# A change to a kernel

A Trainium2 kernel in Tile. Each change is traced through the code before it is run; then its result is given, and at the end why.

## The inputs

From the reference program:

~~~python
D_MODEL = 1024
BATCH = 1
SEQ = 512
DEPTH = 2
GRID_W = 64
CTX_LEN = 256
HEAD_DIM = 64
ROPE_FREQS = HEAD_DIM // 4
ROPE_THETA = 10000.0
Q_BLOCK = 128
EPS = 1e-6
ATTN_SCALE = HEAD_DIM ** -0.5
FOURIER_GROUP_DIM = 64
FOURIER_GROUPS = (3 * D_MODEL // 8) // FOURIER_GROUP_DIM
FOURIER_WIDTH = FOURIER_GROUPS * FOURIER_GROUP_DIM
DIFF_HEADS = D_MODEL // 256
DIFF_QK_WIDTH = DIFF_HEADS * 2 * HEAD_DIM
DIFF_V_DIM = 2 * HEAD_DIM
DIFF_V_WIDTH = DIFF_HEADS * DIFF_V_DIM
GQA_Q_HEADS = D_MODEL // 128
GQA_GROUP = 4
GQA_KV_HEADS = GQA_Q_HEADS // GQA_GROUP
GQA_Q_WIDTH = GQA_Q_HEADS * HEAD_DIM
GQA_KV_WIDTH = GQA_KV_HEADS * HEAD_DIM
CONV_WIDTH = 3 * D_MODEL // 8
CONV_KERNEL = 31
N_BRANCHES = 4
D_FF = 4 * D_MODEL
N_MOD = 6
KV_SIZES = (DIFF_QK_WIDTH, DIFF_V_WIDTH, GQA_KV_WIDTH, GQA_KV_WIDTH)
REST_SIZES = (FOURIER_WIDTH, DIFF_QK_WIDTH, GQA_Q_WIDTH, 2 * CONV_WIDTH, N_BRANCHES * D_MODEL)
KV_COLS = sum(KV_SIZES)
IN_COLS = KV_COLS + sum(REST_SIZES)
def setup_inputs(seed=0):
    out = dict(first_inputs(seed))
    for name, value in second_inputs(seed + 1).items():
        if name != "x":
            out[name + "_2"] = value
    return out
def setup_inputs(seed=0):
    import zlib
    import numpy as np
    out = dict(_drawn_inputs(seed))
    spreads = {}
    factors = {'g_pre_mix': 5.258,
     'g_post_mix': 5.6,
     'g_pre_mlp': 5.24,
     'g_post_mlp': 5.543,
     'q_norm': 8.0,
     'k_norm': 8.0,
     'diff_lambda': 6.058,
     'diff_subln': 8.0,
     'conv_dw_bias': 8.0,
     'conv_ln_g': 8.0,
     'conv_ln_b': 8.0,
     'norm_g_2': 3.197,
     'mla_q_a_norm_2': 8.0,
     'mla_kv_a_norm_2': 8.0,
     'mla_q_norm_2': 8.0,
     'mla_k_norm_2': 8.0,
     'swa_q_norm_2': 8.0,
     'swa_k_norm_2': 8.0,
     'swa_sinks_2': 200.0}
    for name, (base, spread) in spreads.items():
        noise = np.random.default_rng([zlib.crc32(name.encode()), seed]).standard_normal(out[name].shape)
        drawn = base * np.exp(spread * noise) if base else spread * noise
        out[name] = __import__('jax').numpy.asarray(drawn.astype(out[name].dtype))
    for name, factor in factors.items():
        out[name] = (out[name] * factor).astype(out[name].dtype)
    return out
~~~

## The kernel

This version passes the check below. Parts that the changes do not touch are left out, as marked.

~~~python
import itertools
import math
from collections import deque
from contextlib import ExitStack, contextmanager
import numpy as np
import concourse.bass as bass
import concourse.tile as tile
from concourse import mybir
from concourse._compat import with_exitstack
F32 = mybir.dt.float32
F32R = mybir.dt.float32r
BF16 = mybir.dt.bfloat16
# ... lines 13 to 20 left out
SEQ = 512
CTX = 256
# ... lines 23 to 72 left out
class Net:
    def __init__(self, ctx, tc, I, out):
        self.tc, self.nc, self.I, self.out = tc, tc.nc, I, out
        self.V, self.A, self.G, self.P = tc.nc.vector, tc.nc.scalar, tc.nc.gpsimd, tc.nc.tensor
        pool = lambda **k: ctx.enter_context(tc.tile_pool(**k))
        self.cp = pool(name="cp", bufs=1)
        self.wp = pool(name="wp", bufs=1)
        self.hp = pool(name="hp", bufs=8)
        self.dr = pool(name="dr", bufs=1, space=DRAM)
        self.nd = 0
    def mark(self, name):
        pass
    def dma(self, out, in_):
        self.nc.sync.dma_start(out=out, in_=in_)
    def split(self, hi, lo, src):
        self.A.copy(out=hi, in_=src)
        self.V.tensor_tensor(out=lo, in0=src, in1=hi.bitcast(F32), op=ALU.subtract)
    def split_by(self, hi, lo, src, g):
        self.A.activation(out=hi, in_=src, func=AF.Copy, scale=g)
        self.V.scalar_tensor_tensor(out=lo, in0=src, scalar=g, in1=hi.bitcast(F32), op0=ALU.mult, op1=ALU.subtract)
    def raw(self, shape, name="raw"):
        return self.wp.tile(shape, F32, tag="wr", name=name, bufs=NR)
    def wpiece(self, segs, nk, cols):
        raw = self.raw([128, nk, cols])
        for ap, off, n in segs:
            self.dma(raw[:, :, off:off + n], ap)
        h = self.wp.tile([128, nk, cols], F32R, tag="wh", name="wh", bufs=NW)
        l = self.wp.tile([128, nk, cols], F32R, tag="wl", name="wl", bufs=NW)
        self.split(h, l, raw)
        return h, l
    def mm3(self, out, items, first=True, last=True):
        n = len(items)
        mm = self.P.matmul
        for k, (lh, ll, rh, rl) in enumerate(items):
            mm(out=out, lhsT=lh, rhs=rh, start=first and k == 0, stop=False)
            mm(out=out, lhsT=lh, rhs=rl, start=False, stop=False)
            mm(out=out, lhsT=ll, rhs=rh, start=False, stop=last and k == n - 1)
    def mmps(self, cols=512, tag="mm"):
        return self.ps.tile([128, cols], F32, tag=tag, name=tag, bufs=self.pbufs[tag])
    @contextmanager
    def phase(self, name, **pbufs):
        with self.tc.tile_pool(name=name, bufs=1, reuse_waits="tile") as p, \
                self.tc.tile_pool(name="ps" + name, bufs=1, space=PSUM, reuse_waits="tile") as ps:
# ... lines 116 to 130 left out
    def weave(self, tasks, fills, depth):
        tasks, fills = deque(tasks), deque(fills)
        mt, ft = sum(t[2] for t in tasks), sum(f[1] for f in fills)
        md = fd = 0.0
        done, active = set(), []
        while tasks or active:
            while tasks and len(active) < depth and not set(tasks[0][3]) - done:
                active.append(tasks.popleft())
            assert active
            for t in list(active):
                if next(t[0], self) is self:
                    active.remove(t)
                    done.add(t[4])
                    continue
                md += t[2] / t[1]
                while fills and fd + fills[0][1] / 2 <= md * ft / mt:
                    f, c = fills.popleft()
                    fd += c
                    f()
        for f, _ in fills:
            f()
    def wview(self, w):
        return w.rearrange("(k p) f -> p k f", p=128)
    def dtile(self, shape, name):
        self.nd += 1
        nm = f"{name}{self.nd}"
        return self.dr.tile(shape, F32, tag=nm, name=nm)
    def consts(self):
        cp, I = self.cp, self.I
# ... lines 160 to 166 left out
        at = 0
# ... lines 168 to 186 left out
        self.V.tensor_copy(out=self.pc, in_=tp)
# ... lines 188 to 191 left out
        cp, I = self.c1, self.I
# ... lines 193 to 195 left out
        self.A.activation(out=t, in_=x, func=AF.Tanh, scale=0.5)
        self.V.scalar_tensor_tensor(out=t, in0=t, scalar=1.0, in1=x, op0=ALU.add, op1=ALU.mult)
        self.cst = cp.tile([128, 8, 32], F32, name="cst")
        self.V.memset(self.cst, 0.0)
        self.V.tensor_scalar(out=self.cst[:, :, 0:2], in0=t.rearrange("p (v k) -> p k v", v=2), scalar1=0.5, scalar2=None,
                             op0=ALU.mult)
# ... lines 202 to 208 left out
        self.V.tensor_copy(out=self.bcol, in_=tp)
    def setup2(self):
        cp, I = self.c1, self.I
# ... lines 212 to 229 left out
        pool, bufs = self.wm
# ... lines 231 to 255 left out
        pool, bufs = self.wm
        mr = pool.tile([128, 512], F32, tag="wm", name="mrow", bufs=bufs)
        self.A.copy(out=mr, in_=ps)
        return mr
    def mods_end(self, l, ch, mr, tag):
        I = self.I
        kind, half = ch // 2, ch % 2
# ... lines 263 to 278 left out
    def mods_gain(self, l, which, half):
        o = self.pc_off["g_pre_mix" if which == 0 else "g_pre_mlp"] + l * 8 + half * 4
        ks = slice(half * 4, half * 4 + 4)
        gv = self.pc[:, o:o + 4].unsqueeze(2).to_broadcast([128, 4, 2])
        self.V.scalar_tensor_tensor(out=self.modG[l][:, which, ks], in0=self.modc[l][:, 2 * which + 1, ks], scalar=1.0,
                                    in1=gv, op0=ALU.add, op1=ALU.mult)
# ... lines 285 to 287 left out
        cp, I, V, A = self.c1, self.I, self.V, self.A
# ... lines 289 to 294 left out
        V.tensor_scalar(out=self.qg, in0=qn, scalar1=0.125, scalar2=None, op0=ALU.mult)
# ... lines 296 to 310 left out
        V.tensor_tensor(out=lt[:, 4:6], in0=l4[:, :, 0], in1=l4[:, :, 1], op=ALU.mult)
        s2 = cp.tile([128, 2], F32, tag="ls", name="ls")
        V.tensor_reduce(out=s2, in_=lt[:, 4:6], axis=AX.X, op=ALU.add)
        A.activation(out=s2, in_=s2, func=AF.Exp)
        n = cp.tile([128, 1], F32, name=f"nlam{l}")
        V.tensor_scalar(out=n, in0=s2[:, 1:2], scalar1=s2[:, 0:1], scalar2=-lam_init, op0=ALU.subtract, op1=ALU.add)
        self.nlam[l] = n
        sb = cp.tile([128, 1], F32, name=f"sub{l}")
        V.tensor_scalar(out=sb, in0=self.col("diff_subln", l, 0, 1), scalar1=1.0 - lam_init, scalar2=None, op0=ALU.mult)
        self.sub[l] = sb
    def new_hT(self, pool, T, tag):
        gs = [[pool.tile([128, 4, T], F32R, tag=f"{tag}{p}", name=f"{tag}{p}", bufs=2) for _ in range(2)] for p in "hl"]
        return [[g[k // 4][:, k % 4] for k in range(KD)] for g in gs] + gs
    def norm_tile(self, pool, x, G, S, hT, t):
        A, V = self.A, self.V
        self.unit_rms(pool, x)
        ts = slice(t * 128, t * 128 + 128)
        for kk in range(2):
            tp = self.mmps(512, "tp")
            for q in range(4):
                self.transpose(tp[:, q * 128:q * 128 + 128], x[kk][:, q * 128:q * 128 + 128])
            f = x[kk].rearrange("p (k c) -> p k c", k=4)
            for q in range(4):
                k = 4 * kk + q
                src = tp[:, q * 128:q * 128 + 128]
                if S is None:
                    A.activation(out=f[:, q], in_=src, func=AF.Copy, scale=G(k))
                else:
                    A.activation(out=f[:, q], in_=src, func=AF.Identity, scale=G(k), bias=S(k))
            self.split(hT[2][kk][:, :, ts], hT[3][kk][:, :, ts], f)
# ... lines 341 to 348 left out
    def hview(self, tt, k):
        hT, t = (self.hx, tt) if tt < 4 else (self.hc, tt - 4)
        ts = slice(t * 128, t * 128 + 128)
        return hT[0][k][:, ts], hT[1][k][:, ts]
    def proj_nat(self, pieces, tt, c0, c1):
        ps = self.mmps(512)
# ... lines 355 to 359 left out
    def nat_pieces(self, wv, segs, nk=2):
# ... lines 361 to 378 left out
        for T, t0, yd in streams:
# ... lines 380 to 413 left out
        V = self.V
        t1 = ap.tile([128, n * 64], F32, tag="rt1", name="rt1", bufs=1)
        t2 = ap.tile([128, n * 64], F32, tag="rt2", name="rt2", bufs=1)
        V.tensor_tensor(out=t1.rearrange("p (s d) -> p s d", d=64), in0=src.rearrange("p (s d) -> p s d", d=64),
                        in1=cos.unsqueeze(1).to_broadcast([128, n, 64]), op=ALU.mult)
# ... lines 419 to 431 left out
    def put_k(self, U, tt, src):
        ks = slice(tt * 128, tt * 128 + 128)
# ... lines 434 to 436 left out
        V, A = self.V, self.A
        isq = tt < 4 or full
        c0 = 0 if isq else 128
        ps = self.proj_nat(pieces, tt, c0, 384)
# ... lines 441 to 461 left out
        self.A.activation(out=sq[:, :n * 64], in_=src, func=AF.Square)
        ss = ap.tile([128, 4], F32, tag="ss", name="ss", bufs=4)
        self.V.tensor_reduce(out=ss[:, :n], in_=sq[:, :n * 64].rearrange("p (h d) -> p h d", d=64), axis=AX.X, op=ALU.add)
# ... lines 465 to 467 left out
        V, A = self.V, self.A
        ps = self.proj_nat(pieces, tt, 0, 256)
# ... lines 470 to 486 left out
        V = self.V
        ps = self.proj_nat(pieces, tt, 0, 256)
# ... lines 489 to 508 left out
    def scores(self, q, k, k0, K, b):
        S = self.ps.tile([128, 1024], F32, tag="S", name="S", bufs=self.pbufs["S"])
# ... lines 511 to 518 left out
        self.V.tensor_reduce(out=st[:, 0:1], in_=S[:, :K], axis=AX.X, op=ALU.max, negate=True)
        E = ap.tile([128, 768], F32, tag="E", name="E", bufs=self.nE)
        self.A.activation(out=E[:, :K], in_=S[:, :K], func=AF.Exp, bias=st[:, 0:1], accum_out=st[:, 1:2])
        return E, st
    def p_transposed(self, ap, E, nkt, dst):
        for i in range((nkt + 2) // 3):
# ... lines 525 to 528 left out
            hi, lo = dst(i, n)
            self.split(hi, lo, tp[:, :n * 128].rearrange("p (k c) -> p k c", k=n))
    def attn_diff(self, ap, l, U, tt, yst):
        self.mark("adiff")
        V, A = self.V, self.A
# ... lines 534 to 538 left out
        V.reciprocal(out=r[:, 0:1], in_=s0[:, 1:2])
        V.reciprocal(out=r[:, 1:2], in_=s1[:, 1:2])
        V.scalar_tensor_tensor(out=r[:, 2:3], in0=r[:, 1:2], scalar=s0[:, 1:2], in1=self.nlam[l], op0=ALU.mult,
                               op1=ALU.mult)
        V.scalar_tensor_tensor(out=E0[:, :K], in0=E1[:, :K], scalar=r[:, 2:3], in1=E0[:, :K], op0=ALU.mult, op1=ALU.add)
        pts = []
        def dst(i, n):
            h, lo = [ap.tile([128, 3, 128], F32R, tag="PT", name="pt", bufs=self.nPT) for _ in range(2)]
# ... lines 547 to 549 left out
        O = self.mmps(256, "tp")
# ... lines 551 to 556 left out
        A.copy(out=o, in_=O[:, 128:256])
        V.tensor_tensor(out=o, in0=O[:, 0:128], in1=o, op=ALU.add)
        sq = ap.tile([128, 256], F32, tag="sq", name="osq", bufs=1)[:, :128]
        ss = ap.tile([128, 1], F32, tag="oss", name="oss", bufs=4)
        A.activation(out=sq, in_=o, func=AF.Square, scale=r[:, 0:1], accum_out=ss)
        rs = self.rstd(ap, ss, 128)
        V.tensor_scalar(out=o, in0=o, scalar1=r[:, 0:1], scalar2=rs, op0=ALU.mult, op1=ALU.mult)
# ... lines 564 to 566 left out
        A.activation(out=yst[:, t * 128:t * 128 + 128], in_=tp, func=AF.Copy, scale=self.sub[l])
    def attn_gqa(self, ap, KV, Q, tt, ysts):
        self.mark("agqa")
        V, A = self.V, self.A
# ... lines 571 to 575 left out
        for g in range(2):
# ... lines 577 to 584 left out
            O = self.mmps(256, "tp")
# ... lines 586 to 598 left out
        ps = self.mmps(512, tag)
# ... lines 600 to 604 left out
        for T, hT, gd, _ in streams:
            ps = self.tproj1(pc, hT, T)
            g = ap.tile([128, T], F32, tag="gt", name="gt", bufs=self.ngt)
            self.A.activation(out=g, in_=ps[:, :T], func=AF.Tanh, scale=0.5)
            self.dma(gd[br][f], g)
    def conv_item(self, ap, l, wv, f, streams):
        self.mark("convp")
        pcs = [self.wcols(wv, UC0 + o + f * 128) for o in (0, 384)]
        V = self.V
        vs = []
        for T, hT, _, cyd in streams:
# ... lines 616 to 618 left out
            t = ap.tile([128, T], F32, tag="gt", name="gt", bufs=self.ngt)
# ... lines 620 to 623 left out
        for (T, hT, _, cyd), v in zip(streams, vs):
# ... lines 625 to 633 left out
    def phase_A(self, l, full, dx, dc):
        tc = self.tc
        wv = self.wview(self.I["w_in"][l])
        with self.phase("F", mm=5, tp=2) as fp:
            self.fourier(fp, wv, [(SEQ, 0, dx["y"])] + ([(CTX, 4, dc["y"])] if full else []))
        self.nq, self.nv, self.nE, self.nPT, self.ngt = 12, 11, 3, 6, 2
        streams = [(SEQ, self.hx, dx["g"], dx["cy"])] + ([(CTX, self.hc, dc["g"], dc["cy"])] if full else [])
        with self.phase("A", S=2, tp=2, mm=2) as ap:
# ... lines 642 to 649 left out
            gates = [(lambda br=br, f=f: self.gate_item(ap, l, wv, br, f, streams)) for br in range(4) for f in range(8)]
# ... lines 651 to 667 left out
            for u in range(6):
                steps = {}
                if u < 3:
                    nxt = self.new_unit(ap)
                    pcs = self.nat_pieces(wv, self.diff_segs(u + 1))
# ... lines 673 to 686 left out
                yst = {}
                for tt in toks:
                    if tt in qt:
                        s = 0 if tt < 4 else 1
                        if s not in yst:
                            n = 1 if u < 4 else 2
                            yst[s] = [ap.tile([128, CTX if s else SEQ], F32, tag="yst", name="yst", bufs=3) for _ in range(n)]
# ... lines 694 to 697 left out
                        if tt in (3, 5):
                            yd = (dc if s else dx)["y"]
# ... lines 700 to 714 left out
    def big(self, bp, T=512, dt=F32, name="big"):
        return bp.tile([128, T], dt, tag="big", name=name, bufs=self.nbig)
    def bigs(self, bp, n, T, dt, name):
        per = 512 // T
        ts = [self.big(bp, 512, dt, name) for _ in range((n + per - 1) // per)]
        return [ts[i // per][:, i % per * T:i % per * T + T] for i in range(n)]
    def half_split(self, bp, z, T):
        h, lo = self.bigs(bp, 2, T, F32R, "ys")
        self.A.activation(out=h, in_=z, func=AF.Copy, scale=0.5)
        self.V.scalar_tensor_tensor(out=lo, in0=z, scalar=0.5, in1=h.bitcast(F32), op0=ALU.mult, op1=ALU.subtract)
        return h, lo
    def load_split(self, bp, src, T):
        r = bp.tile([128, T], F32, tag="gt", name="yr", bufs=self.ngt)
        self.dma(r, src)
        h, lo = self.bigs(bp, 2, T, F32R, "ys")
        self.split(h, lo, r)
        return h, lo
    def conv_norm(self, bp, streams):
        V, A = self.V, self.A
# ... lines 734 to 738 left out
        for S, t in [(S, t) for S in streams for t in range(S["T"] // 128)] + [(None, None)]:
            self.mark("convout")
            if S is not None:
                y = S["cy"]
                tp = self.mmps(384, "tp")
                ts = slice(t * 128, t * 128 + 128)
# ... lines 745 to 763 left out
    def conv_act(self, bp, l, S):
        V, T = self.V, S["T"]
        out = []
        for f in range(3):
            z = S["cy"][f]
            t = bp.tile([128, T], F32, tag="gt", name="gt", bufs=self.ngt)
            V.tensor_scalar(out=z, in0=z, scalar1=self.col("conv_ln_g", l, f, 3), scalar2=self.col("conv_ln_b", l, f, 3),
                            op0=ALU.mult, op1=ALU.add)
            self.A.activation(out=t, in_=z, func=AF.Tanh, scale=0.5)
            V.scalar_tensor_tensor(out=z, in0=t, scalar=1.0, in1=z, op0=ALU.add, op1=ALU.mult)
            out.append(self.half_split(bp, z, T))
        return out
    def merge_pair(self, bp, wb, fp, br, streams, ys, tick):
        V = self.V
        nk = len(ys[0])
        bw = self.wpiece([(wb[:, :, fp * 256:fp * 256 + 256], 0, 256)], nk, 256)
        for S, y in zip(streams, ys):
            T, m = S["T"], S["m"]
            if fp >= len(m):
                m.append(self.bigs(bp, 2, T, F32, "m"))
            for f in range(2):
                i = 2 * fp + f
                fs = slice(f * 128, f * 128 + 128)
                g = bp.tile([128, T], F32, tag="gt", name="gt", bufs=self.ngt)
                self.dma(g, S["d"]["g"][br][i])
                pb = self.mmps(512)
                self.mm3(pb[:, :T], [(bw[0][:, k, fs], bw[1][:, k, fs], y[k][0], y[k][1]) for k in range(nk)])
                o = m[fp][f] if br == 0 else g
                V.scalar_tensor_tensor(out=o, in0=g, scalar=1.0, in1=pb[:, :T], op0=ALU.add, op1=ALU.mult)
                if br:
                    V.tensor_tensor(out=m[fp][f], in0=m[fp][f], in1=g, op=ALU.add)
                tick()
                self.mark("merge")
    def out_chunk(self, bp, wv, ys, o, first, last, tick=lambda: None):
        nk = len(ys[0])
        def piece(half, j):
            return self.wpiece([(wv[:, 2 * j:2 * j + 2, half * 512:half * 512 + 512], 0, 512)], 2, 512)
        def block(s, t, half, pcs):
            ps = self.mmps(512, "ac")
            ts = slice(t * 128, t * 128 + 128)
            self.mm3(ps, [(ys[s][k][0][:, ts], ys[s][k][1][:, ts], pcs[k // 2][0][:, k % 2], pcs[k // 2][1][:, k % 2])
                          for k in range(nk)])
            if first:
                first(s, t, half, ps)
            else:
                self.V.tensor_tensor(out=o[s][t][half], in0=ps, in1=o[s][t][half], op=ALU.add)
            tick()
        pairs = [(s, t) for s in range(len(ys)) for t in range(ys[s][0][0].shape[1] // 128)]
        if last is None:
            for half in range(2):
                pcs = [piece(half, j) for j in range(nk // 2)]
                for s, t in pairs:
                    block(s, t, half, pcs)
        else:
            pcs = [[piece(half, j) for j in range(nk // 2)] for half in range(2)]
            for s, t in pairs:
                for half in range(2):
                    block(s, t, half, pcs[half])
                last(s, t)
    def post_rows(self, bp, row, gpost):
        out = []
        for h in range(2):
            hs = slice(h * 512, h * 512 + 512)
            a = self.big(bp, 512, F32, "gb")
            b = bp.tile([128, 512], F32, tag="gt", name="gp", bufs=self.ngt)
# ... lines 829 to 831 left out
            out.append(a)
        return out
    def post_tile(self, bp, S, t, o, gb):
        A, V = self.A, self.V
# ... lines 836 to 840 left out
        rs = slice(t * 128, t * 128 + 128)
        x = []
        for h in range(2):
            hs = slice(h * 512, h * 512 + 512)
            x.append(self.big(bp, 512, F32, "xr"))
            self.dma(x[h], S["src"][rs, hs])
            V.scalar_tensor_tensor(out=o[h], in0=o[h], scalar=r, in1=gb[h], op0=ALU.mult, op1=ALU.mult)
            V.tensor_tensor(out=x[h], in0=x[h], in1=o[h], op=ALU.add)
            self.dma(S["dst"][rs, hs], x[h])
        self.norm_tile(bp, x, *S["norm"], S["hT"], t)
    def mixer_B(self, bp, l, streams, tick=lambda: None, mid=lambda: None):
        self.mark("merge")
        for S in streams:
            S["m"] = []
        for br, (wn, a, b) in enumerate((("w_br_fourier", 0, 3), ("w_br_diff", 3, 7), ("w_br_gqa", 7, 11), ("w_br_conv", 0, 0))):
            if br < 3:
                ys = [[self.load_split(bp, S["d"]["y"][k], S["T"]) for k in range(a, b)] for S in streams]
            else:
                ys = yc
# ... lines 860 to 862 left out
            for fp in range(4):
                self.merge_pair(bp, wb, fp, br, streams, ys, tick)
                if 4 * br + fp >= 1:
                    next(cit, None)
                    self.mark("merge")
# ... lines 868 to 870 left out
        self.mark("wout")
        o = [[[None, None] for _ in range(S["T"] // 128)] for S in streams]
        wv = self.wview(self.I["w_out"][l])
# ... lines 874 to 876 left out
        for c in range(2):
# ... lines 878 to 880 left out
            self.out_chunk(bp, wv[:, 4 * c:4 * c + 4], mt, o, None if c else first,
                           (lambda s, t: self.post_tile(bp, streams[s], t, o[s][t], gbs[s])) if c else None)
    def out_rows(self, bp, l, which, streams):
        gbs = []
        for S in streams:
            v = S["vec"]
            gbs.append(self.post_rows(bp, self.modrow[l][which][v:v + 1, :],
                                      self.I[("g_post_mix", "g_post_mlp")[which]][l:l + 1, :]))
            S["hT"] = self.new_hT(*S["hpool"])
        return gbs
    def mlp(self, bp, l, streams, tick=lambda: None, tail=lambda: None):
        self.mark("mlp")
        w1 = self.wview(self.I["w_ff1"][l])
        w2 = self.wview(self.I["w_ff2"][l])
        o = [[[None, None] for _ in range(S["T"] // 128)] for S in streams]
        hT = [S["hT"] for S in streams]
        V, A = self.V, self.A
# ... lines 898 to 900 left out
        def ff1(c):
            hid = [[] for _ in streams]
            for g in range(2):
                c0 = c * 512 + g * 256
                pcs = [self.wpiece([(w1[:, 4 * j:4 * j + 4, c0:c0 + 256], 0, 256)], 4, 256) for j in range(2)]
                for f in range(2):
                    fs = slice(f * 128, f * 128 + 128)
                    for s, S in enumerate(streams):
                        T = S["T"]
                        ps = self.tproj(pcs, fs, hT[s], T, self.mmps(512))
                        r = bp.tile([128, T], F32, tag="gt", name="gt", bufs=self.ngt)
# ... lines 912 to 915 left out
                        hid[s].append((a, b))
                    tock()
            return hid
        def tock():
            tick()
            self.mark("mlp")
        pend = None
        for c in range(8):
            hid = ff1(c)
            if pend is not None:
# ... lines 926 to 928 left out
        self.mark("mlp")
# ... lines 930 to 933 left out
    def load_unit(self, bp, src, xT):
        x = bp.tile([128, D], F32, tag="x0", name="x0", bufs=4)
        self.dma(x, src)
        x = [x[:, 0:512], x[:, 512:]]
        self.unit_rms(bp, x)
        for kk in range(2):
            tp = self.mmps(512, "tp")
# ... lines 941 to 943 left out
    def modulate(self, xT, k, G):
        for t0, t1, hT, (g, s) in ((0, 4, self.hx, G[0]), (4, 6, self.hc, G[1])):
            x = xT[:, t0:t1, k]
            hi, lo = [h[k].rearrange("p (t c) -> p t c", c=128) for h in hT[:2]]
            self.A.activation(out=hi, in_=x, func=AF.Identity, scale=g(k), bias=s(k))
            self.V.tensor_scalar(out=x, in0=x, scalar1=g(k), scalar2=s(k), op0=ALU.mult, op1=ALU.add)
            self.V.tensor_tensor(out=lo, in0=x, in1=hi.bitcast(F32), op=ALU.subtract)
    def first_block(self):
        tc, I = self.tc, self.I
        self.nbig, self.ngt = 37, 3
        x_in = I["x"].rearrange("b s d -> (b s) d")
        c_in = I["ctx"].rearrange("b s d -> (b s) d")
        def dset(T):
            return {"y": [self.dtile([128, T], "yd") for _ in range(11)], "cy": [self.dtile([128, T], "cyd") for _ in range(3)],
                    "g": [[self.dtile([128, T], "gd") for _ in range(8)] for _ in range(4)]}
        dx, dc = dset(SEQ), dset(CTX)
        xs = [self.dtile([SEQ, D], "xs") for _ in range(4)]
        cs = [self.dtile([CTX, D], "cs") for _ in range(2)]
        hxp, hcp = (self.hp, SEQ, "hx"), (self.hcp, CTX, "hc")
        with self.phase("N", mm=3, tp=4) as bp:
# ... lines 964 to 966 left out
            def chunk(ch, w):
                self.mark("mods")
                ps = self.mmps(512)
# ... lines 970 to 976 left out
            self.hx, self.hc = self.new_hT(*hxp), self.new_hT(*hcp)
            xT = bp.tile([128, 6, KD, 128], F32, name="xT")
            chunk(0, w)
            for n, ch in enumerate((2, 1, 3)):
                self.mark("norm0")
# ... lines 982 to 984 left out
                if n != 1:
                    self.mods_gain(0, 0, n // 2)
                    self.mark("norm0")
                    G = [self.modGS(0, 0, v) for v in range(2)]
# ... lines 989 to 993 left out
        self.ngt = 3
        with self.phase("B", mm=3, ac=3, tp=2) as bp:
            self.wm = (bp, 2)
            X = {"T": SEQ, "vec": 0, "src": x_in, "dst": xs[0], "norm": self.modGS(0, 1, 0), "hpool": hxp, "d": dx}
            C = {"T": CTX, "vec": 1, "src": c_in, "dst": cs[0], "norm": self.modGS(0, 1, 1), "hpool": hcp, "d": dc}
# ... lines 999 to 1006 left out
            X["next"] = {"src": xs[0], "dst": xs[1], "norm": self.modGS(1, 0, 0)}
            C["next"] = {"src": cs[0], "dst": cs[1], "norm": self.modGS(1, 0, 1)}
            its = itertools.chain(self.mods_stream(0, (10, 11), "tp"), self.mods_stream(1, range(12), "tp"))
            self.mlp(bp, 0, [X, C], lambda: next(its, None), tail)
        self.hx, self.hc = X["hT"], C["hT"]
        self.phase_A(1, False, dx, None)
        self.ngt = 3
        with self.phase("B", mm=3, ac=3, tp=2) as bp:
            X.update({"src": xs[1], "dst": xs[2], "norm": self.modGS(1, 1, 0)})
            self.mixer_B(bp, 1, [X])
            X["next"] = {"src": xs[2], "dst": xs[3], "norm": ((lambda k: self.col("norm_g_2", 0, k, 8)), None)}
            self.mlp(bp, 1, [X])
        self.hx = X["hT"]
        return xs[3]
    def second_consts(self, cp):
        I = self.I
        self.identR = cp.tile([128, 128], F32R, name="identR")
        self.A.copy(out=self.identR, in_=self.ident)
# ... lines 1025 to 1027 left out
        self.A.copy(out=self.causR, in_=cr)
# ... lines 1029 to 1034 left out
        for l in range(DEPTH):
# ... lines 1036 to 1048 left out
            self.g2.append(d)
# ... lines 1050 to 1054 left out
            self.gc.append(g)
# ... lines 1056 to 1065 left out
    def rope2(self, ap, x, tab, n):
# ... lines 1067 to 1073 left out
        V.tensor_tensor(out=x, in0=x, in1=tm, op=ALU.add)
    def head_norm(self, ap, src, n, d, extra=None):
        sq = ap.tile([128, 384], F32, tag="sq", name="sq", bufs=1)
        sv = sq[:, :n * d].rearrange("p (h d) -> p h d", d=d)
        self.A.activation(out=sv, in_=src, func=AF.Square)
        ss = ap.tile([128, 6], F32, tag="ss", name="ss", bufs=6)
        self.V.tensor_reduce(out=ss[:, :n], in_=sv, axis=AX.X, op=ALU.add)
        if extra is not None:
            self.G.tensor_tensor(out=ss[:, :n], in0=ss[:, :n], in1=extra.to_broadcast([128, n]), op=ALU.add)
            d += 32
        return self.rstd(ap, ss[:, :n], d, n)
    def layer2(self, l, yd, zd, gd, xsrc, xdst, norm):
        I = self.I
        wv = self.wview(I["w_in_2"][l])
        self.nk2, self.nq2, self.nE2, self.nP2, self.ngt = 2, 4, 4, 4, 4
        with self.phase("A2", S=2, tp=2, O=1, mm=1, fl=2) as ap:
            conv, gates = self.fill2(ap, l, wv, zd, gd)
            with self.tc.tile_pool(name="M2", bufs=1, reuse_waits="tile") as mp:
                B = {"mp": mp}
                tasks = []
                def start():
                    B["p1"] = self.nat_pieces(wv, [(0, 416)])
                    B["qlT"] = mp.tile([128, 2, 2, 512], F32R, tag="qlT", name="qlT", bufs=1)
                    B["kvT"] = mp.tile([128, 2, 512], F32R, tag="kvT", name="kvT", bufs=1)
                    B["kr"] = mp.tile([128, 4, 32], F32, tag="kr", name="kr", bufs=1)
                    B["krs"] = mp.tile([128, 4], F32, tag="krs", name="krs", bufs=1)
                def weights():
                    wq = self.wview(I["mla_w_qb_2"][l])
                    B["pq"] = [self.wpiece([(wq[:, k:k + 1, :], 0, 768)], 1, 768) for k in range(2)]
                    B["pk"] = self.wpiece([(self.wview(I["mla_w_kvb_2"][l]), 0, 1024)], 1, 1024)
                for t in range(4):
                    tasks.append((self.mla_latent(ap, l, t, B, start if t == 0 else None), 2, 5.4, [], f"lat{t}"))
                for half in range(2):
                    qk = [(self.mla_qk(ap, l, half, t, B, weights if half == 0 and t == 0 else None), 4, 3.2, ["lat3"],
                           f"qk{half}{t}") for t in range(4)]
                    at = [[(self.attn_mla(ap, half, i, hd, B, yd), 3, 0.5 + 0.4 * i, [f"qk{half}{i}"], f"at{half}{i}{hd}")
                           for hd in range(4)] for i in range(4)]
                    tasks += qk[:2] + at[0] + [qk[2]] + at[1] + [qk[3]] + at[2] + at[3]
                self.weave(tasks, [f(mp) for f in conv] + gates[:4], 2)
            with self.tc.tile_pool(name="B2", bufs=1, reuse_waits="tile") as bp:
                B["mp"] = bp
                tasks = []
# ... lines 1116 to 1139 stand in the diff
            self.mark("wout2")
            y, g = src(k)
            z = ap.tile([128, 512], F32, tag="gt", name="z", bufs=self.ngt)
            self.dma(z, y)
            if g is not None:
# ... lines 1145 to 1172 stand in the diff
        if start:
            start()
        qlT, kvT, kr, krs = B["qlT"], B["kvT"], B["kr"], B["krs"]
        ts = slice(t * 128, t * 128 + 128)
        ps = self.proj_nat(B["p1"], t, 0, 416)
        sq = ap.tile([128, 384], F32, tag="sq", name="sq", bufs=1)
        ss = ap.tile([128, 6], F32, tag="ss", name="ss", bufs=6)
        A.activation(out=sq[:, 0:256], in_=ps[:, 0:256], func=AF.Square, accum_out=ss[:, 0:1])
# ... lines 1181 to 1185 left out
        A.activation(out=qn[:, 0:256], in_=ps[:, 0:256], func=AF.Copy, scale=rq)
        A.activation(out=qn[:, 256:384], in_=ps[:, 256:384], func=AF.Copy, scale=rk)
        V.tensor_copy(out=kr[:, t], in_=ps[:, 384:416])
        self.rope2(ap, kr[:, t:t + 1], g2["tab"][:, t, 2:4], 1)
        yield
        self.mark("mlaproj")
        tp = self.mmps(384, "tp")
        for j in range(3):
            self.transpose(tp[:, j * 128:j * 128 + 128], qn[:, j * 128:j * 128 + 128])
        for j in range(3):
            g = self.col("mla_q_a_norm_2", l, j, 2) if j < 2 else self.col("mla_kv_a_norm_2", l, 0, 1)
            hi, lo = (qlT[:, j, 0, ts], qlT[:, j, 1, ts]) if j < 2 else (kvT[:, 0, ts], kvT[:, 1, ts])
            self.split_by(hi, lo, tp[:, j * 128:j * 128 + 128], g)
        yield
    def mla_qk(self, ap, l, half, t, B, weights):
        V, A, g2 = self.V, self.A, self.g2[l]
        self.mark("mlaqk")
# ... lines 1203 to 1205 left out
        if t == 0:
            B["kT", half] = [B["mp"].tile([128, 4, 512], F32R, tag="k2", name="k2", bufs=self.nk2) for _ in range(2)]
            B["vt", half] = B["mp"].tile([128, 4, 4, 128], F32R, tag="v2", name="v2", bufs=2)
        kT, vt = B["kT", half], B["vt", half]
        ts = slice(t * 128, t * 128 + 128)
        ps = self.mmps(512)
        cs = slice(half * 384, half * 384 + 384)
        self.mm3(ps[:, :384], [(qlT[:, k, 0, ts], qlT[:, k, 1, ts], pq[k][0][:, 0, cs], pq[k][1][:, 0, cs])
# ... lines 1214 to 1219 left out
        yield
        self.mark("mlaqk")
        ps = self.mmps(512)
        cs = slice(half * 512, half * 512 + 512)
        self.mm3(ps, [(kvT[:, 0, ts], kvT[:, 1, ts], pk[0][:, 0, cs], pk[1][:, 0, cs])])
# ... lines 1225 to 1229 left out
        V.tensor_tensor(out=kn[:, :, 64:96], in0=kr[:, t:t + 1].to_broadcast([128, 4, 32]),
                        in1=r.unsqueeze(2).to_broadcast([128, 4, 32]), op=ALU.mult)
        yield
        self.mark("mlaqk")
        q = B["q", half, t] = ap.tile([128, 2, 4, 128], F32R, tag="q2", name="q2", bufs=self.nq2)
        for n, src, hi, lo in ((0, qn, q[0:96, 0], q[0:96, 1]), (1, kn, kT[0][0:96, :, ts], kT[1][0:96, :, ts])):
            tp = self.mmps(512, "tp")
            for h in range(4):
# ... lines 1238 to 1256 stand in the diff
        q, kT, vt = B["q", half, i], B["kT", half], B["vt", half]
        K = (i + 1) * 128
        S = self.mmps(512, "S")
        for n, (u, v) in enumerate(((0, 0), (0, 1), (1, 0))):
            P.matmul(out=S[:, :K], lhsT=q[0:96, u, hd], rhs=kT[v][0:96, hd, :K], start=n == 0, stop=False)
        P.matmul(out=S[:, K - 128:K], lhsT=self.identR, rhs=self.causR, start=False, stop=True)
        st = ap.tile([128, 3], F32, tag="st", name="st", bufs=8)
# ... lines 1264 to 1267 left out
        A.activation(out=E[:, :K], in_=E[:, :K], func=AF.Copy, scale=st[:, 2:3])
        yield
        self.mark("amla")
        tp = self.mmps(512, "tp")
# ... lines 1272 to 1275 left out
        self.split(ph[:, :i + 1], pl[:, :i + 1], tp[:, :K].rearrange("p (k c) -> p k c", c=128))
        yield
        self.mark("amla")
        if hd == 0:
            B["O"] = self.mmps(512, "O")
        O = B["O"]
        for k in range(i + 1):
            for m, p in enumerate((ph, pl)):
# ... lines 1284 to 1290 stand in the diff
        self.mark("swaproj")
        if t == 0:
            B["sp"] = self.nat_pieces(wv, [(2976 + 384 * part, 384)])
            if part:
                B["sk"] = [B["mp"].tile([128, 2, 512], F32R, tag="k2", name="k2s", bufs=self.nk2) for _ in range(2)]
                B["sv"] = B["mp"].tile([128, 4, 2, 128], F32R, tag="v2", name="v2s", bufs=1)
        ts = slice(t * 128, t * 128 + 128)
        ps = self.proj_nat(B["sp"], t, 0, 384)
# ... lines 1299 to 1309 left out
        yield
        self.mark("swaproj")
        tp = self.mmps(384, "tp")
        for j in range(3):
            self.transpose(tp[:, j * 128:j * 128 + 128], qn[:, 2 * j:2 * j + 2].rearrange("p h d -> p (h d)"))
        gq, gk = self.gc[l][:, 2:3], self.gc[l][:, 3:4]
        if part == 0:
            q = B["sq", t] = ap.tile([128, 2, 4, 128], F32R, tag="q2", name="q2", bufs=self.nq2)
            self.split_by(q[:, 0, 0:3], q[:, 1, 0:3], tp.rearrange("p (j c) -> p j c", j=3), gq)
        else:
            q, kT = B["sq", t], B["sk"]
            self.split_by(q[:, 0, 3], q[:, 1, 3], tp[:, 0:128], gq)
# ... lines 1322 to 1328 stand in the diff
        w = 256 - lo
        ks = slice((i + 1) * 128 - w, (i + 1) * 128)
        E = []
        for b in range(2):
            self.mark("aswa")
            S = self.ps.tile([128, 2, 256], F32, tag="S", name="S", bufs=self.pbufs["S"])
            for a in range(2):
                h = 4 * g + 2 * a + b
                for n, (u, v) in enumerate(((0, 0), (0, 1), (1, 0))):
                    P.matmul(out=S[:, a, lo:], lhsT=q[64 * b:64 * b + 64, u, h // 2], rhs=kT[64 * b:64 * b + 64, v, ks],
                             start=n == 0, stop=False)
                P.matmul(out=S[:, a, lo:], lhsT=self.identR, rhs=self.swabR[:, h, lo:], start=False, stop=True)
            st = ap.tile([128, 10], F32, tag="sst", name="sst", bufs=4)
            ns = g2["swa_sinks_2"][:, 4 * g + 2 * b:4 * g + 2 * b + 2]
            V.tensor_reduce(out=st[:, 0:2], in_=S[:, :, lo:], axis=AX.X, op=ALU.max, negate=True)
            V.tensor_tensor(out=st[:, 2:4], in0=st[:, 0:2], in1=ns, op=ALU.min)
            e = ap.tile([128, 2, 256], F32, tag="E", name="E", bufs=self.nE2)
            for a in range(2):
                A.activation(out=e[:, a, lo:], in_=S[:, a, lo:], func=AF.Exp, bias=st[:, 2 + a:3 + a],
                             accum_out=st[:, 4 + a:5 + a])
            V.tensor_tensor(out=st[:, 6:8], in0=st[:, 2:4], in1=ns, op=ALU.subtract)
            A.activation(out=st[:, 6:8], in_=st[:, 6:8], func=AF.Exp)
            V.tensor_tensor(out=st[:, 8:10], in0=st[:, 4:6], in1=st[:, 6:8], op=ALU.add)
            V.reciprocal(out=st[:, 8:10], in_=st[:, 8:10])
            V.tensor_tensor(out=e[:, :, lo:], in0=e[:, :, lo:], in1=st[:, 8:10].unsqueeze(2).to_broadcast([128, 2, w]),
                            op=ALU.mult)
            E.append(e)
            yield
        blocks = [0, 1] if i else [1]
        pts = []
        for bk in blocks:
            self.mark("aswa")
            tp = self.mmps(512, "tp")
            for hd in range(4):
                self.transpose(tp[:, hd * 128:hd * 128 + 128], E[hd % 2][:, hd // 2, bk * 128:bk * 128 + 128])
            ph = ap.tile([128, 4, 128], F32R, tag="PT", name="ph", bufs=self.nP2)
            pl = ap.tile([128, 4, 128], F32R, tag="PT", name="pl", bufs=self.nP2)
            pts.append((ph.rearrange("p h c -> p (h c)"), pl.rearrange("p h c -> p (h c)")))
            self.split(*pts[-1], tp)
            yield
        self.mark("aswa")
        O = self.mmps(512, "O")
# ... lines 1371 to 1377 stand in the diff
        def proj(c0):
            self.mark("fill2")
            return self.tproj1(self.wcols(wv, c0), self.hx, SEQ, "fl")
        def gtile():
            return ap.tile([128, 512], F32, tag="gt", name="gt", bufs=self.ngt)
        def silu2(ps):
            t, p = gtile(), gtile()
            A.activation(out=t, in_=ps, func=AF.Tanh, scale=0.5)
            A.copy(out=p, in_=ps)
            V.scalar_tensor_tensor(out=t, in0=t, scalar=1.0, in1=p, op0=ALU.add, op1=ALU.mult)
            return t
        conv, gates = [], []
        for f in range(4):
            ch = {}
            def i_h(mp, f=f, ch=ch):
                p = proj(928 + 128 * f)
                ch["h"] = mp.tile([128, 512], F32, tag="ch", name="ch", bufs=1)
                A.copy(out=ch["h"], in_=p)
            def i_c(mp, f=f, ch=ch):
                p = proj(1952 + 128 * f)
                u = mp.tile([128, 514], F32, tag="cu", name="cu", bufs=1)
# ... lines 1399 to 1405 left out
                for j in range(1, 3):
                    V.scalar_tensor_tensor(out=y, in0=u[:, j:j + 512], scalar=wcol[j], in1=y, op0=ALU.mult, op1=ALU.add)
            def i_b(mp, f=f, ch=ch):
                p = gtile()
                A.copy(out=p, in_=proj(1440 + 128 * f))
                V.tensor_tensor(out=ch["h"], in0=p, in1=ch["h"], op=ALU.mult)
            def i_g(mp, f=f, ch=ch):
                s = silu2(proj(2464 + 128 * f))
                V.tensor_tensor(out=s, in0=s, in1=ch["h"], op=ALU.mult)
                self.dma(zd[f], s)
# ... lines 1416 to 1428 stand in the diff
            for l in range(DEPTH):
                norm = ((lambda k: self.col("norm_g_2", 1, k, 8)), None) if l == 0 else None
                self.layer2(l, yd, zd, gd, xsrc if l == 0 else xm, xm if l == 0 else self.out, norm)
@with_exitstack
def tile_net(ctx, tc, I, out, dbg=None):
    net = Net(ctx, tc, I, out)
    if dbg == "b2":
        net.ngt = 3
        net.hx = net.new_hT(net.hp, SEQ, "hx")
        with net.phase("B", mm=3, ac=3, tp=2) as bp:
            net.consts()
            for t in range(4):
                x = bp.tile([128, D], F32, tag="x0", name="x0", bufs=4)
                net.dma(x, I["xb"][t * 128:t * 128 + 128, :])
                net.norm_tile(bp, [x[:, 0:512], x[:, 512:]], lambda k: net.col("norm_g_2", 0, k, 8), None, net.hx, t)
        net.second_block(I["xb"])
        return net
    with tc.tile_pool(name="c1", bufs=1) as c1, tc.tile_pool(name="hc", bufs=8) as hcp:
# ... lines 1447 to 1460 left out
def kernel(**inputs):
# ... lines 1462 to 1466 left out
    I = {n: nc.dram_tensor(n, a.shape, mybir.dt.from_np(a.dtype), kind="ExternalInput").ap() for n, a in arrays.items()}
    out = nc.dram_tensor("out", (SEQ, D), F32, kind="ExternalOutput").ap()
# ... lines 1469 to 1471 left out
    return r.results[0]["out"].reshape(1, SEQ, D)
~~~

## The check

Each version is built for the chip and then run in the instruction-level simulator with its race detector on. The run must end, and the outputs must be finite and agree with the reference within bounds. A version can fail by a data race, a semaphore race, a deadlock, NaN or inf, wrong values, a read of memory that it has not written, or a refusal by the build. The simulator fills memory that was never written with NaN and refuses most reads of bytes that still belong to an earlier tile. Tile gives a tile its slot at its first write; tiles of one tag take their slots in the order in which the code first writes them, while other ready work may be reordered; a deadlock over slots is found when the kernel is built.

## Change 1, to the kernel above

~~~diff
--- before.py
+++ after.py
@@ -1116,24 +1116,59 @@
                 for part in range(2):
                     for t in range(4):
                         tasks.append((self.swa_qk(ap, l, wv, part, t, B), 2, 4.5, [], f"sw{part}{t}"))
-                for g in range(2):
-                    for i in range(4):
-                        tasks.append((self.attn_swa(ap, l, g, i, B, yd), 5, 3.2, [f"sw1{i}"], f"as{g}{i}"))
                 o = [[None, None] for _ in range(4)]
+                left = [6] * 4
                 wo = self.wview(I["w_out_2"][l])
-                fills = self.out2(ap, bp, wo[:, 4:8], o, lambda k: (zd[k], None), xsrc, None)
-                fills += self.out2(ap, bp, wo[:, 0:4], o, lambda k: (yd[k], gd[k]), None, None)
-                self.weave(tasks, gates[4:] + fills, 2)
-                if norm:
-                    self.hx = self.new_hT(self.hp, SEQ, "hx")
                 def last(t):
                     for half in range(2):
                         self.dma(xdst[t * 128:t * 128 + 128, half * 512:half * 512 + 512], o[t][half])
                     if norm:
-                        self.norm_tile(bp, o[t], *norm, self.hx, t)
-                for f, _ in self.out2(ap, bp, wo[:, 8:12], o, lambda k: (yd[4 + k], gd[4 + k]), None, last):
-                    f()
-    def out2(self, ap, bp, wv, o, src, xsrc, last):
+                        if "hx" not in B:
+                            B["hx"] = self.new_hT(self.hp, SEQ, "hx")
+                        self.norm_tile(bp, o[t], *norm, B["hx"], t)
+                for i in range(4):
+                    for g in range(2):
+                        tasks.append((self.attn_swa(ap, l, g, i, B), 5, 3.2, [f"sw1{i}"], f"as{g}{i}"))
+                    tasks.append((self.swa_out(ap, bp, wo[:, 8:12], i, B, gd[1], o, left, last), 3, 5.2, [f"as0{i}", f"as1{i}"],
+                                  f"ob{i}"))
+                fills = self.out2(ap, bp, wo[:, 4:8], o, left, last, lambda k: (zd[k], None), xsrc)
+                fills += self.out2(ap, bp, wo[:, 0:4], o, left, last, lambda k: (yd[k], gd[0][k]), None)
+                self.weave(tasks, gates[4:] + fills, 2)
+                if norm:
+                    self.hx = B["hx"]
+    def out_block(self, t, half, items, o, left, last, x0=None):
+        self.mark("wout2")
+        ps = self.mmps(512, "fl")
+        self.mm3(ps, items)
+        if x0 is not None:
+            o[t][half] = x0()
+        self.V.tensor_tensor(out=o[t][half], in0=ps, in1=o[t][half], op=ALU.add)
+        left[t] -= 1
+        if not left[t]:
+            last(t)
+    def out_pieces(self, wv, half):
+        return [self.wpiece([(wv[:, 2 * j:2 * j + 2, half * 512:half * 512 + 512], 0, 512)], 2, 512) for j in range(2)]
+    def swa_out(self, ap, bp, wv, t, B, gd, o, left, last):
+        self.mark("wout2")
+        if t == 0:
+            B["wo"] = [self.out_pieces(wv, half) for half in range(2)]
+        g = ap.tile([128, 4, 128], F32, tag="gt", name="g", bufs=self.ngt)
+        self.dma(g, gd[:, :, t * 128:t * 128 + 128].rearrange("k p c -> p k c"))
+        h, lo = [bp.tile([128, 4, 128], F32R, tag="yw", name="yw", bufs=2) for _ in range(2)]
+        for j in range(2):
+            y = B["y", j, t]
+            ks = slice(2 * j, 2 * j + 2)
+            self.V.tensor_tensor(out=y, in0=y, in1=g[:, ks], op=ALU.mult)
+            self.A.activation(out=h[:, ks], in_=y, func=AF.Copy, scale=0.5)
+            self.V.scalar_tensor_tensor(out=lo[:, ks], in0=y, scalar=0.5, in1=h[:, ks].bitcast(F32), op0=ALU.mult,
+                                        op1=ALU.subtract)
+        yield
+        for half in range(2):
+            pcs = B["wo"][half]
+            self.out_block(t, half, [(h[:, k], lo[:, k], pcs[k // 2][0][:, k % 2], pcs[k // 2][1][:, k % 2]) for k in range(4)],
+                           o, left, last)
+            yield
+    def out2(self, ap, bp, wv, o, left, last, src, xsrc):
         V = self.V
         ys, pcs = [], {}
         def prep(k):
@@ -1145,28 +1180,23 @@
                 gt = ap.tile([128, 512], F32, tag="gt", name="g", bufs=self.ngt)
                 self.dma(gt, g)
                 V.tensor_tensor(out=z, in0=z, in1=gt, op=ALU.mult)
-            h, lo = [bp.tile([128, 512], F32R, tag="ys", name="ys", bufs=9) for _ in range(2)]
+            h, lo = [bp.tile([128, 512], F32R, tag="ys", name="ys", bufs=8) for _ in range(2)]
             self.A.activation(out=h, in_=z, func=AF.Copy, scale=0.5)
             V.scalar_tensor_tensor(out=lo, in0=z, scalar=0.5, in1=h.bitcast(F32), op0=ALU.mult, op1=ALU.subtract)
             ys.append((h, lo))
         def block(t, half):
-            self.mark("wout2")
             if half not in pcs:
-                pcs[half] = [self.wpiece([(wv[:, 2 * j:2 * j + 2, half * 512:half * 512 + 512], 0, 512)], 2, 512)
-                             for j in range(2)]
+                pcs[half] = self.out_pieces(wv, half)
             ts = slice(t * 128, t * 128 + 128)
-            ps = self.mmps(512, "fl")
-            self.mm3(ps, [(ys[k][0][:, ts], ys[k][1][:, ts], pcs[half][k // 2][0][:, k % 2], pcs[half][k // 2][1][:, k % 2])
-                          for k in range(4)])
-            if xsrc is not None:
-                x = o[t][half] = bp.tile([128, 512], F32, tag="o", name="o", bufs=8)
+            def x0():
+                x = bp.tile([128, 512], F32, tag="o", name="o", bufs=8)
                 self.dma(x, xsrc[t * 128:t * 128 + 128, half * 512:half * 512 + 512])
-            V.tensor_tensor(out=o[t][half], in0=ps, in1=o[t][half], op=ALU.add)
-            if last and half:
-                last(t)
-        items = [(lambda k=k: prep(k), 0.1) for k in range(4)]
-        order = [(t, h) for t in range(4) for h in range(2)] if last else [(t, h) for h in range(2) for t in range(4)]
-        return items + [(lambda t=t, h=h: block(t, h), 2.6) for t, h in order]
+                return x
+            self.out_block(t, half, [(ys[k][0][:, ts], ys[k][1][:, ts], pcs[half][k // 2][0][:, k % 2],
+                                      pcs[half][k // 2][1][:, k % 2]) for k in range(4)],
+                           o, left, last, x0 if xsrc is not None else None)
+        return [(lambda k=k: prep(k), 0.1) for k in range(4)] + [
+            (lambda t=t, h=h: block(t, h), 2.6) for h in range(2) for t in range(4)]
     def mla_latent(self, ap, l, t, B, start):
         V, A, g2 = self.V, self.A, self.g2[l]
         self.mark("mlaproj")
@@ -1238,19 +1268,12 @@
                 self.transpose(tp[0:96, h * 128:h * 128 + 128], src[:, h])
             self.split_by(hi, lo, tp[0:96].rearrange("p (h c) -> p h c", h=4), self.gc[l][0:96, n:n + 1])
             yield
-    def pv_out(self, ap, O, B, i, yd, o):
-        if i == 0:
-            B["y"] = ap.tile([128, 2, 512], F32, tag="yst", name="yst", bufs=1)
-        y = B["y"]
+    def pv_out(self, ap, O, y):
         tmp = ap.tile([64, 512], F32, tag="ot", name="ot", bufs=1)
         self.A.copy(out=tmp, in_=O[64:128])
         for b in range(2):
-            self.V.tensor_tensor(out=y[64 * b:64 * b + 64, :, i * 128:i * 128 + 128],
-                                 in0=O[0:64].rearrange("p (a b c) -> p a b c", a=2, b=2)[:, :, b],
+            self.V.tensor_tensor(out=y[64 * b:64 * b + 64], in0=O[0:64].rearrange("p (a b c) -> p a b c", a=2, b=2)[:, :, b],
                                  in1=tmp.rearrange("p (a b c) -> p a b c", a=2, b=2)[:, :, b], op=ALU.add)
-        if i == 3:
-            for a in range(2):
-                self.dma(yd[o + a], y[:, a])
     def attn_mla(self, ap, half, i, hd, B, yd):
         V, A, P = self.V, self.A, self.P
         self.mark("amla")
@@ -1284,7 +1307,12 @@
                 P.matmul(out=O[:, hd * 128:hd * 128 + 128], lhsT=vt[:, k, hd], rhs=p[:, k],
                          start=k == 0 and m == 0, stop=k == i and m == 1)
         if hd == 3:
-            self.pv_out(ap, O, B, i, yd, 2 * half)
+            if i == 0:
+                B["y"] = B["mp"].tile([128, 2, 512], F32, tag="yst", name="yst", bufs=1)
+            self.pv_out(ap, O, B["y"][:, :, i * 128:i * 128 + 128])
+            if i == 3:
+                for a in range(2):
+                    self.dma(yd[2 * half + a], B["y"][:, a])
         yield
     def swa_qk(self, ap, l, wv, part, t, B):
         V = self.V
@@ -1322,7 +1350,7 @@
             for g in range(2):
                 self.split_by(kT[g][:, 0, ts], kT[g][:, 1, ts], tp[:, 128 + g * 128:256 + g * 128], gk)
         yield
-    def attn_swa(self, ap, l, g, i, B, yd):
+    def attn_swa(self, ap, l, g, i, B):
         V, A, P, g2 = self.V, self.A, self.P, self.g2[l]
         q, kT, vt = B["sq", i], B["sk"][g], B["sv"]
         lo = 0 if i else 128
@@ -1371,7 +1399,8 @@
         for bk, pt in zip(blocks, pts):
             for m, p in enumerate(pt):
                 P.matmul(out=O, lhsT=vt[:, i - 1 + bk, g], rhs=p, start=bk == blocks[0] and m == 0, stop=bk == 1 and m == 1)
-        self.pv_out(ap, O, B, i, yd, 4 + 2 * g)
+        y = B["y", g, i] = B["mp"].tile([128, 2, 128], F32, tag="ysw", name="ysw", bufs=3)
+        self.pv_out(ap, O, y)
         yield
     def fill2(self, ap, l, wv, zd, gd):
         V, A = self.V, self.A
@@ -1416,13 +1445,14 @@
             conv += [lambda mp, i=i: (lambda: i(mp), 5.2) for i in (i_h, i_c, i_b, i_g)]
         for k in range(8):
             def i_s(k=k):
-                self.dma(gd[k], silu2(proj((416 if k < 4 else 3744 - 512) + 128 * k)))
+                self.dma(gd[0][k] if k < 4 else gd[1][k - 4], silu2(proj((416 if k < 4 else 3744 - 512) + 128 * k)))
             gates.append((i_s, 5.2))
         return conv, gates
     def second_block(self, xsrc):
         tc = self.tc
         xm = self.dtile([SEQ, D], "xm")
-        yd, gd = [[self.dtile([128, SEQ], "yd2") for _ in range(8)] for _ in range(2)]
+        yd, gd0 = [[self.dtile([128, SEQ], "yd2") for _ in range(4)] for _ in range(2)]
+        gd = (gd0, self.dtile([4, 128, SEQ], "gd2"))
         zd = [self.dtile([128, SEQ], "zd") for _ in range(4)]
         with tc.tile_pool(name="c2", bufs=1) as cp:
             self.second_consts(cp)
~~~

### Trace

1. The hunks in order.
 - `layer2`, B2 part: adds `left = [6] * 4`, moves `last` earlier, creates the new hx lazily in `B["hx"]`, reorders SWA tasks i-major, adds tasks `ob{i}`, and keeps both `out2` lists in the weave.
 - New `out_block` (PSUM "fl"), `out_pieces` (wr/wh/wl) and `swa_out` (tags "gt", "yw", reads `B["y", j, t]`, `gd[1]`).
 - `out2`: "ys" goes 9 to 8 slots, uses `out_block`, order is always half-major.
 - `pv_out` takes a destination; `attn_mla` allocates "yst" in M2 and stores `yd[0..3]`.
 - `attn_swa` writes a new "ysw" tile, 3 slots.
 - Gates 4..7 write `gd[1][k - 4]`; `second_block` makes 4 yd, 4 gd0 and one [4,128,SEQ] DRAM tile.

2. Is `gd[1]` written before `swa_out` reads it? The fills are `gates[4:]` (4 × 5.2 = 20.8), then two `out2` lists of 4 × 0.1 + 8 × 2.6 = 21.2 each, so ft = 63.2. Tasks: 8 × 4.5 + 8 × 3.2 + 4 × 5.2 = 82.4. The ratio is 0.767. The fourth gate needs 15.6 + 2.6 = 18.2, hence md ≥ 23.7. The eight `sw` tasks alone bring md to 36, and `ob0` starts later. All gate stores come first in code, and the DRAM tile carries the dependency. `gd[1]` holds k = 4..7 as rows 0..3, matching `ks = slice(2 * j, 2 * j + 2)`.

3. Is `o[t][half]` set when `swa_out` adds into it? Otherwise it is `None`. The zd blocks run half 0 t0..t3, then half 1. Thresholds on md: h0t0 22.5/0.767 = 29.3, h0t1 32.7, h0t2 36.1, h0t3 39.5, h1t0 42.9, h1t1 46.3, h1t2 49.7, h1t3 53.1.
 An i = 0 SWA task has `blocks = [1]`, hence 4 yields of 0.64, not 5. So `as00` and `as10`, run together, end at md = 36 + 8 × 0.64 = 41.12.
 Then `ob0` and `as01` become active. The first `ob0` step gives 42.85, just short of 42.90. `as01` gives 43.49, and h1t0 is emitted. Next, `ob0` does half 0 (set since 29.3), then half 1 after h1t0. The margin is one step, but it is fixed at build time. `ob1` starts near 52.7, when h1t1 is long done; `ob2` near 64.3; `ob3` near 75.9. This closes.

4. Can `assert active` fail? `ob0` waits for `as00` and `as10`, both in front of it. While `as11` runs, `ob1` blocks the head, yet `as11` is active. When it ends both names are in `done`. The assertion holds.

5. `left`: each t gets 2 blocks from zd, 2 from yd, 2 from `swa_out`, total 6. The final decrement calls `last(t)` once, after the add into `o`. Both halves are complete then. Leftover fills run after the loop, so no t is lost.

6. Does the new hx overwrite the old one too soon? `new_hT` takes two tiles each of "hxh" and "hxl" with `bufs=2`, so it reuses the old slots. Readers of the old hx are the `sw` projections and gates, all emitted by md 36. The earliest `last` needs yd's h1t0, fd 52.8 + 1.3 = 54.1, md 70.5. `self.hx` is reassigned only after the weave, and `B` is new per layer. The releases precede the reuse in code order.

7. Slots of "ysw". `y00` and `y10` are live, then `ob0`'s first step reads both. `as01` ends later, `as11` after it, and `ob1` reads both. At most 2 live against 3 slots. "yw": two tiles per `ob`, released by its two blocks before the next `ob` begins. "gt": `g` is used up within one step.

8. "ys" at 8: the first `prep` four take 8 tiles. The second four come after h1t3 in code, so every release they need is earlier. In "PT", `as01` runs beside `ob0`; by the time `as11` reaches its third step `as01` has issued its O matmuls. Two tasks with four PT tiles each no longer overlap.

9. Weight slots. `B["wo"]` holds 4 pieces from `ob0` to `ob3`. zd half 0 ends at md 39.5, before. zd half 1 takes 2 more at 43.49, yd half 0 takes 2 at about 57, after zd half 1 ended, and yd half 1 takes 2 at 70.5 after yd half 0. So 6 are live at once in "wh" and "wl". Fewer than 6 would stop h1t0's "fl" tile, which is ahead of `ob0`'s in that tag, and block for ever. `NW` is on a line left out. The code does interleave 4 pieces of a projection with further pieces, such as `sp` with the gates, though scheduling could serve that with fewer. No printed line contradicts 6. This stays open.

10. PSUM. `out_block` and gates use "fl" (2), allocated and read in the same step. `norm_tile` inside the weave takes "tp" (2); every other "tp" user splits before its yield, so none is held across. "O" with one slot is allocated and evacuated by `pv_out` in one step for SWA. The start flags are untouched; each tile is its own bank.

11. Layout. `y[64 * b:64 * b + 64]` is [64,2,128], and `O[0:64]` viewed `[:, :, b]` is [64,2,128]: head 2a + b lands at partitions 64b, column block a. Chunk 2g + a of `wo[:, 8:12]` is what the old `yd[4 + 2 * g + a]` fed. `h[:, k]` is [128,128], tokens in columns, as lhsT. The scale 0.5 balances silu2's factor two. Only one PSUM input goes into each VectorE add; the Trainium skill's PSUM page says a second would read as zeros.

12. MLA: `B["y"]` is made at hd 3, i 0, stored at i 3 to `yd[0..3]`; the later read `yd[k]`, k < 4, matches, and half 1 reuses the slot after the stores.

13. Space in B2: ap loses "yst" 4 KiB, bp gains 3 KiB "ysw" and 4 KiB "yw", "ys" loses 2 KiB; net +1 KiB. In M2 the 4 KiB merely moves. The total cannot be formed.

14. Forecast: the riskiest accesses are `ob0`'s add into `o[0][1]`, closed by h1t0 at md 43.49, and the six live weight slots, which rest on the unseen `NW`. Nothing printed fails; a pass is expected, with deadlock as the main alternative.

Verdict before the run: it passes the check (chance of passing: 70 in 100).

### Result

The version passed the check.

## Why change 1 passed

A near version deadlocked:

~~~text
DeadlockException: Deadlock detected!
Tile wh_28632 (needed by I-28634, InstTensorCopy from kernel.py::88) is waiting for a slot of tag 'wh' (without tag= or offset=, a tile's tag is its name) of pool 'wp' (bufs=6); all of that tag's slots are held by wh_28258, wh_28264, wh_28270, wh_28276, wh_28312, wh_28318.
Tile ys_28282 (needed by I-28285, InstActivation from kernel.py::1162) is waiting for a slot of tag 'ys' (without tag= or offset=, a tile's tag is its name) of pool 'B2' (bufs=8); all of that tag's slots are held by ys_27986, ys_27987, ys_27992, ys_27993, ys_27998, ys_27999, ys_28004, ys_28005.
[cut]
~~~

From that version to this one:

~~~diff
--- before.py
+++ after.py
@@ -1155,5 +1155,5 @@
         g = ap.tile([128, 4, 128], F32, tag="gt", name="g", bufs=self.ngt)
         self.dma(g, gd[:, :, t * 128:t * 128 + 128].rearrange("k p c -> p k c"))
-        h, lo = [bp.tile([128, 4, 128], F32R, tag="ys", name="ys", bufs=8) for _ in range(2)]
+        h, lo = [bp.tile([128, 4, 128], F32R, tag="yw", name="yw", bufs=2) for _ in range(2)]
         for j in range(2):
             y = B["y", j, t]
@@ -1400,5 +1400,5 @@
             for m, p in enumerate(pt):
                 P.matmul(out=O, lhsT=vt[:, i - 1 + bk, g], rhs=p, start=bk == blocks[0] and m == 0, stop=bk == 1 and m == 1)
-        y = B["y", g, i] = B["mp"].tile([128, 2, 128], F32, tag="ysw", name="ysw", bufs=4)
+        y = B["y", g, i] = B["mp"].tile([128, 2, 128], F32, tag="ysw", name="ysw", bufs=3)
         self.pv_out(ap, O, y)
         yield
~~~

The riskiest point is `ob0`. When `swa_out` first splits into `h, lo`, the eight "ys" tiles from the four zd `prep` calls are still live, since each zd block reads all four pairs and the last block, h1t3, is emitted only once md has passed 53.1, against about 42.9 for `ob0`'s first step. The line `h, lo = [bp.tile([128, 4, 128], F32R, tag="yw", name="yw", bufs=2) ...]` gives that split its own slots.

The near version took them from "ys". Its message shows `ys_28282`, wanted by an InstActivation, with all 8 slots held by `ys_27986` to `ys_28005`, likely the zd splits. Those free only after h1t1 to h1t3. By the stated rule that tiles of one tag are first written in code order, their "fl" tiles come after those of `ob0`'s two blocks, which need `h`. That closes the cycle. `wh_28632` is a consequence: of its six holders four are likely `B["wo"]` and two zd half 1, which never retires.

In the passing version `ob0` runs, zd half 1 finishes, and "wh" and "ys" free in turn. The "ysw" change from 4 to 3 has no part in the printed lines of the message, and taking a slot away cannot be what removed a wait.

On a chip. No chip run of this version is shown, and a pass in the simulator leaves that open.

The trace in hindsight. Step 7 decided it: "yw" has two tiles per `ob`, released before the next, so the split never queues behind "ys"; the trace did not add that a shared tag would close a cycle. Step 3's md values recount correctly: 42.85 after `ob0`'s first step, 42.90 needed, 43.49 after `as01`. Step 9 rested on the left-out `NW`; the near message prints `bufs=6` for 'wh', and the pass confirms that six live pieces fit. Step 13 could not form a total; the build accepted the space.

To carry over. When a woven task takes a tag that a longer-lived list already fills, check whether the blocks that would free those slots come later in code than the new task, in another tag they share such as "fl".
